# A change to a kernel

A Trainium2 kernel in raw Bass for eight cores. Each change is traced through the code before it is run; then its result is given, and at the end why.

## The inputs

From the reference program:

~~~python
D_MODEL = 2048
BATCH = 1
SEQ = 512
DEPTH = 2
DEC_BATCH = 8
DEC_SEQ = 4
PAST_LEN = 2048
PAGE_SIZE = 128
D_MIX = D_MODEL
HEAD_DIM = 64
D_ATT = D_MIX // 2
N_HEADS = D_ATT // HEAD_DIM
N_KV_HEADS = 4
GROUP = N_HEADS // N_KV_HEADS
D_KV = N_KV_HEADS * HEAD_DIM
WINDOW = 128
ROPE_THETA = 10000.0
D_POOL = D_MIX // 4
POOL_WINDOWS = (2, 4, 8, 16)
N_POOL_GROUPS = len(POOL_WINDOWS)
POOL_GROUP_DIM = D_POOL // N_POOL_GROUPS
POOL_HIST = max(POOL_WINDOWS) - 1
D_SGU = D_MIX - D_ATT - D_POOL
CHUNK = 128
N_SGU_HEADS = 4
SGU_HEAD_DIM = D_SGU // N_SGU_HEADS
SPLIT_SIZES = (D_ATT, D_KV, D_KV, D_ATT, D_POOL, D_POOL, D_SGU, D_SGU, D_SGU)
D_IN = sum(SPLIT_SIZES)
EPS = 1e-6
kernel_name = "hymba_swa_pool_sgu_step"
_drawn_inputs = setup_inputs
def setup_inputs(seed: int = 0) -> dict:
    key = jax.random.key(seed)
    ks = jax.random.split(key, 16)
    nrm = jax.random.normal
    win = min(WINDOW, PAST_LEN)
    return {
        "x_prompt": nrm(ks[0], (BATCH, SEQ, D_MODEL), jnp.float32),
        "x_sample": nrm(ks[1], (DEC_BATCH, DEC_SEQ, D_MODEL), jnp.float32),
        "cache_k": nrm(ks[2], (DEPTH, DEC_BATCH, win, N_KV_HEADS, HEAD_DIM), jnp.float32),
        "cache_v": nrm(ks[3], (DEPTH, DEC_BATCH, win, N_KV_HEADS, HEAD_DIM), jnp.float32),
        "state_pool": nrm(ks[4], (DEPTH, DEC_BATCH, POOL_HIST, D_POOL), jnp.float32),
        "w_in": nrm(ks[5], (DEPTH, D_MODEL, D_IN), jnp.float32) * D_MODEL ** -0.5,
        "w_out": nrm(ks[6], (DEPTH, D_MIX, D_MODEL), jnp.float32) * D_MIX ** -0.5,
        "norm_pre": 1.0 + 0.1 * nrm(ks[7], (DEPTH, D_MODEL), jnp.float32),
        "norm_post": 1.0 + 0.1 * nrm(ks[8], (DEPTH, D_MODEL), jnp.float32),
        "attn_sinks": 0.5 * nrm(ks[9], (DEPTH, N_HEADS), jnp.float32),
        "pool_w": nrm(ks[10], (DEPTH, N_POOL_GROUPS, POOL_GROUP_DIM, POOL_GROUP_DIM), jnp.float32) * POOL_GROUP_DIM ** -0.5,
        "pool_scale": 1.0 + 0.1 * nrm(ks[11], (DEPTH, D_POOL), jnp.float32),
        "sgu_ln_g": 1.0 + 0.1 * nrm(ks[12], (DEPTH, D_SGU), jnp.float32),
        "sgu_ln_b": 0.02 * nrm(ks[13], (DEPTH, D_SGU), jnp.float32),
        "sgu_w": nrm(ks[14], (DEPTH, N_SGU_HEADS, CHUNK, CHUNK), jnp.float32) * CHUNK ** -0.5,
        "sgu_b": 1.0 + 0.1 * nrm(ks[15], (DEPTH, N_SGU_HEADS, CHUNK), jnp.float32),
    }
def setup_inputs(seed=0):
    import zlib
    import numpy as np
    out = dict(_drawn_inputs(seed))
    spreads = {}
    factors = {'attn_sinks': 6.083, 'sgu_ln_b': 2.77}
    for name, (base, spread) in spreads.items():
        noise = np.random.default_rng([zlib.crc32(name.encode()), seed]).standard_normal(out[name].shape)
        drawn = base * np.exp(spread * noise) if base else spread * noise
        out[name] = __import__('jax').numpy.asarray(drawn.astype(out[name].dtype))
    for name, factor in factors.items():
        out[name] = (out[name] * factor).astype(out[name].dtype)
    return out
~~~

## The kernel

This version passes the check below. Parts that the changes do not touch are left out, as marked.

~~~python
from contextlib import ExitStack
import numpy as np
import concourse.bass as bass
from concourse import mybir
F32 = mybir.dt.float32
F32R = mybir.dt.float32r
ALU = mybir.AluOpType
ACT = mybir.ActivationFunctionType
AX_X = mybir.AxisListType.X
P = 128
CORES = 8
D = 2048
KT = D // P
DEPTH = 2
SEQ = 512
CB = SEQ // CORES
WIN = 128
HB = WIN // CB
DT = 4
HD = 64
NH, NKV, GROUP = 16, 4, 4
SCALE = HD ** -0.5
POOLW = (2, 4, 8, 16)
HIST = 15
# ... lines 25 to 29 left out
SMP = (NPRE + 1) * CB
NCOL = SMP + DT
F = (WIN, 2 * WIN)
SLOTS = (HB + 1, 1)
JG = (0, HB)
NF = tuple(NCOL - f for f in F)
NFMAX = NF[0]
KEYS = WIN + CB
PADH = HIST + 1
EXT = tuple(PADH + s * CB + PADH + DT for s in SLOTS)
VS_LEAD, XB_LEAD = CB, PADH
NB = 56
KV0, VS0, Q0, XB0, U0, GB0, GC0, GA0, OUT0 = 0, 4, 8, 16, 20, 24, 28, 32, 40
COL = {VS0: 4096, Q0: 0, XB0: 2560, U0: 3584, GB0: 3072, GC0: 4608, GA0: 1536}
KV_COLS = (1280, 1408, 1024, 1152)
OUT_ORDER = list(range(8, 16)) + list(range(0, 8))
HK = KT // 2
RAW1, RAW2 = 5, 10
# ... lines 48 to 60 stand in the diff
NTAB, NATT, NMIX, OUTS = 6, 4, 8, 6
def grouped(l, n):
    return l == DEPTH - 1 and n >= Q0
def group(n):
    return (n - Q0) // 4
def done_at(l, n):
    if not grouped(l, n):
        return n
    return n - n % 4 + 4 if GA0 <= n < OUT0 else n + 4
def unit_at(l, m, after):
    u, rest = divmod(m - after[l] - A0[l], UNIT_EVERY[l])
    return u if rest == 0 and 0 <= u < UNITS[l] else None
EVAC, GATE, GATED, MIXS = ([{} for _ in range(DEPTH)] for _ in range(4))
for _l in range(DEPTH):
    for _n in range(VS0, NB):
# ... lines 76 to 84 stand in the diff
_last = {}
for _i, _at in enumerate(SPLITS):
    _slot = (_i if _at[0] == 0 else 2 * (_at[1] - Q0) + _at[2]) % HS[_at[0]]
    WHERE[_at], SHARER[_at] = _slot, _last.get(_slot)
# ... lines 89 to 91 left out
def side_plan(l):
    plan = {}
    def at(n, k, key):
# ... lines 95 to 121 left out
def first_col(l, n):
    if n < VS0:
        return F[l] - WIN
    if VS0 <= n < Q0:
        return F[l] - VS_LEAD
    if XB0 <= n < U0:
        return F[l] - XB_LEAD
    return F[l]
# ... lines 130 to 133 left out
LANDS, BEFORE = {}, {}
_last, _uses = {}, {}
for _l in range(DEPTH):
# ... lines 137 to 139 left out
        LANDS[_at], BEFORE[_at] = (_slot, _uses.get(_slot, 0) + 1), _last.get(_slot)
# ... lines 141 to 146 left out
for _l in range(DEPTH):
    for _n, _k in sorted(PLANS[_l]):
# ... lines 149 to 152 left out
def program(nc, xt, w_units, cos_t, sin_t, mask_t, smask_t, inv_t, wmask_t, tri_t, ident_t, g_pre_t, g_post_t, g_row,
            kc, vc, kc_rows, vc_rows, state_t, sink_t, ssink_t, pool_w, pscale_t, ln_g, ln_b, wt_t, wts_t, bs_t,
            y_out, k_out, v_out, pool_out, vn_out, nk_s, nv_s):
    with ExitStack() as ctx:
        ctx.enter_context(nc.allow_non_contiguous_dma(reason="small parameters and the last columns of a few tiles"))
        def sb(name, shape, dt=F32):
            return ctx.enter_context(nc.sbuf_tensor(name, shape, dt))
        def sem(name):
            return ctx.enter_context(nc.semaphore(name))
# ... lines 162 to 164 left out
        w_hi, w_lo = ([sb(f"{n}{j}", [P, HK, P], F32R) for j in range(HS[0])] for n in ("w_hi", "w_lo"))
# ... lines 166 to 171 left out
        g_tok = sb("g_tok", [P, 2 * KT * (XB_LEAD + NF[1])])[0:NF[1], 0:D]
# ... lines 173 to 175 left out
        cos, sin, rms, acc = (sb(n, [P, NCOL]) for n in ("cos", "sin", "rms", "acc"))
# ... lines 177 to 183 left out
        ident, ones = sb("ident", [P, P]), sb("ones", [P, P])
        g_pre, g_post = sb("g_pre", [P, DEPTH * KT]), sb("g_post", [P, DEPTH * KT])
# ... lines 186 to 193 left out
        vz, krot = sb("vz", [P, 2, NCOL]), sb("krot", [P, 2, NCOL])
        ksw = sb("ksw", [P, 2, NCOL])
# ... lines 196 to 206 left out
        sms, ess = sb("sms", [NH, 6, NKV]), sb("ess", [NH, NKV])
        ext = [sb(f"ext{l}", [P, 4, EXT[l]]) for l in range(DEPTH)]
        win_a, win_b = sb("win_a", [P, EXT[0]]), sb("win_b", [P, EXT[0]])
        vsz = sb("vsz", [P, 4, VS_LEAD + NFMAX])
# ... lines 211 to 217 stand in the diff
        zl = sb("zl", [P, 2, NFMAX + XB_LEAD])
        rpost = sb("rpost", [P, NFMAX])
        sq = sb("sq", [P, 2, NCOL])
        w += [x[:, t:t + HK, 0:P] for t in (0, HK)] + [vn[:, 1:3, :].rearrange("p j (t c) -> p (j t) c", c=P)]
        mix_flat = mix[:, :, :].rearrange("p t n -> p (t n)")
        mixes = [mix[:, :, :], mix_flat[:, 0:KT * NF[1]].rearrange("p (t n) -> p t n", n=NF[1])]
        w += [mix_flat[:, KT * NF[1] + i * HK * P:KT * NF[1] + (i + 1) * HK * P].rearrange("p (t c) -> p t c", c=P) for i in range(2)]
        sq_flat = sq[:, :, :].rearrange("p e n -> p (e n)")
        y_tok = [v_tok[0:NF[1], 2 * q:2 * q + 2, :].rearrange("p e n -> p (e n)") for q in range(3)] + [zt[0:NF[1], :]]
        y_junk = sq[0:NF[1], :, :].rearrange("p e n -> p (e n)")[:, 0:4 * P]
        y_sums, y_inv = sb("y_sums", [P, 4]), sb("y_inv", [P, 3])
# ... lines 229 to 234 stand in the diff
        set_up, kv_used, half_used, z_ready, z_free, evac_done = (sem(n) for n in (
            "set_up", "kv_used", "half_used", "z_ready", "z_free", "evac_done"))
        k_swapped, q_swapped = sem("k_swapped"), sem("q_swapped")
        group_done, zt_ready, h2_hi_ready, h2_ready = sem("group_done"), sem("zt_ready"), sem("h2_hi_ready"), sem("h2_ready")
        lo_ready = sem("lo_ready")
        w_hi_ready, w_split, h_hi_ready, mix_hi_ready, mix_ready = (sem(n) for n in (
            "w_hi_ready", "w_split", "h_hi_ready", "mix_hi_ready", "mix_ready"))
        h_ready, sq_ready, acc_done, x_sum_done = sem("h_ready"), sem("sq_ready"), sem("acc_done"), sem("x_sum_done")
        yg_ready, upd_ready, x_ready, x_ready_v = sem("yg_ready"), sem("upd_ready"), sem("x_ready"), sem("x_ready_v")
        y_squared, y_total, y_rms, y_inv_ready, g_tok_in = (sem(n) for n in ("y_squared", "y_total", "y_rms", "y_inv_ready", "g_tok_in"))
        side_full = [sem(f"side_full{j}") for j in range(4)]
        side_free = [sem(f"side_free{j}") for j in range(4)]
        kv_raw, k_ready, kct_ready = sem("kv_raw"), sem("k_ready"), sem("kct_ready")
        max_ready, exp_ready, den_ready, norm_ready = (sem(n) for n in ("max_ready", "exp_ready", "den_ready", "norm_ready"))
# ... lines 249 to 255 stand in the diff
            eng.nop(nofuse=True)
        class Own:
            def __init__(self, eng, s):
                self.eng, self.s, self.n = eng, s, 0
            def mark(self, ins):
                ins.then_inc(self.s, 1)
                self.n += 1
            def settle(self):
                self.eng.wait_ge(self.s, self.n)
        class Sides:
            def __init__(self, eng, l):
                self.eng, self.l = eng, l
            def bank(self, *key):
                return B[SIDE[(self.l,) + key][0]]
# ... lines 270 to 279 left out
            def filled(self, ins, *key):
# ... lines 281 to 288 stand in the diff
            if n in (2, 3):
                eng.wait_ge(k_ready, l * 2 + n - 1)
# ... lines 291 to 323 left out
        def group_bank(n):
            return Z[group(n) % 2] if n < OUT0 else Z[group(n) - group(OUT0)]
# ... lines 326 to 330 left out
        def y_at(n):
            return mix[:, n, 0:NF[0]]
        @block.sync
        def _(sp):
            def load_tables():
                for dst, src in ((mask[:, :, :], mask_t), (smask[:, :], smask_t), (wmask[:, :, :], wmask_t), (tri[:, :], tri_t),
# ... lines 337 to 342 stand in the diff
            def load_pooling(l):
                c0 = EXT[l] - DT - HIST
                for dst, src in ((ext[l][:, :, c0:c0 + HIST], state_t[l]),
                                 (poolw[:, :, :], pool_w[l].rearrange("g c d -> c g d")), (pscale[:, :], pscale_t[l])):
                    sp.dma_start(dst, src).then_inc(mix_in, 16)
# ... lines 348 to 354 left out
            def load_x(t0, t1, q):
                sp.dma_start(x[:, t0:t1, :], xt[:, t0:t1, :]).then_inc(x_in[q], 16)
            def load_half(l, n, hf):
                slot, _ = LANDS[(l, n, hf)]
                before = BEFORE[(l, n, hf)]
                if before in SPLITS:
                    low_ready(sp, before)
                elif before:
# ... lines 363 to 369 stand in the diff
                for dst, src in ((v_out[l], vz[:, :, NCOL - DT - WIN:NCOL]), (k_out[l], krot[:, :, NCOL - DT - WIN:NCOL]),
                                 (nk_s[l], kc_rows[l, DT:WIN]), (nv_s[l], vc_rows[l, DT:WIN])):
                    sp.dma_start(dst, src).then_inc(out_done, 16)
            def write_rows(l):
                evacuated(sp, l, U0 - 1)
                sp.wait_ge(vn_ready, sum(SLOTS[:l + 1]) + l + 1)
                sp.dma_start(pool_out[l], ext[l][:, :, EXT[l] - DT - PADH - HIST:EXT[l]]).then_inc(out_done, 16)
                sp.dma_start(vn_out[l], vn[0:DT, 3, :]).then_inc(out_done, 16)
            for l in range(DEPTH):
                late = ((RAW1, RAW2)[l] + 1) // 2
                for n in range(NB):
                    if n == VS0 + 6 + late:
                        write_keys(l)
# ... lines 383 to 388 stand in the diff
                        load_pooling(0)
# ... lines 390 to 393 left out
                    if l == 0 and n == OUT0 + 3:
                        sp.wait_ge(gate_done, GC0 - GB0)
# ... lines 396 to 403 left out
                    if l == 0 and n == OUT0 + 8:
                        sp.wait_ge(gate_done, GA0 - GB0 + 1)
                        load_attention(1)
                    if l == DEPTH - 1 and n == OUT0 + 8:
                        sp.wait_ge(group_done, group(OUT0))
                        for r0, r1 in ((0, CB), (CB, NF[1])):
# ... lines 410 to 417 stand in the diff
                for r0, r1 in ((0, CB), (CB, NF[1])):
                    sp.dma_start(y_out[r0:r1, q * 4 * P:(q + 1) * 4 * P], x_tok[r0:r1, q * 4 * P:(q + 1) * 4 * P]).then_inc(y_done, 16)
            sp.wait_ge(y_done, 16 * 8)
            sp.wait_ge(out_done, 16 * OUTS * DEPTH)
        @block.tensor
        def _(pe):
            pe.wait_ge(set_up, 2)
            for l in range(DEPTH):
                side = Sides(pe, l)
                s, f, nf, ub = SLOTS[l], F[l], NF[l], UBASE[l]
                kv0 = f - WIN
# ... lines 429 to 542 left out
                def landed(n, hf):
                    if (l, n, hf) in SPLITS:
                        low_ready(pe, (l, n, hf))
                    else:
                        slot, use = LANDS[(l, n, hf)]
                        pe.wait_ge(w_landed[slot], 16 * use)
# ... lines 549 to 593 left out
                def mixers(i):
                    def rhs(part):
                        if part is not None:
                            return mixed(l, i, part)
                        return hs[:, 2 * i:2 * i + 2, :, 0:NFMAX // 2].rearrange("p a e n -> p e a n") if i < HK else mix_late[:, i - HK, :, :]
                    return rhs
                if l:
                    bank_read(pe, l - 1, NB - 1)
# ... lines 602 to 608 stand in the diff
                    for b in range(VS0):
                        mm = product(Z[b][:, 0:NCOL - kv0], n, k, kk * 4 + b, hf, columns(k, kv0))
# ... lines 611 to 647 left out
        def _(act):
# ... lines 649 to 665 stand in the diff
                    act.wait_ge(z_ready, n + 1)
                    if n - 2 >= VS0:
                        bank_read(act, 0, n - 2)
                    act.activation(zl[:, n % 2, 0:c], Z[n % NZ][:, c:2 * c], ACT.Copy).then_inc(lo_ready, 1)
            def split_mixer(l, i):
                act.wait_ge(gate_done, l * KT + i + 1)
                act.activation(mixed(l, i, 0), mixer(l, i), ACT.Copy).then_inc(mix_hi_ready, 1)
            for l in range(DEPTH):
                side = Sides(act, l)
                s, f, nf, ub = SLOTS[l], F[l], NF[l], UBASE[l]
                kv0 = f - WIN
                def root(key, dst, src):
                    side.wait_full(key, 0)
                    side.freed(act.activation(dst, src, ACT.Sqrt, bias=eps[:, 0:1]), key, 0)
# ... lines 680 to 684 left out
                def exps(u):
                    act.wait_ge(max_ready, ub + u + 1)
                    for hp in range(2):
                        act.activation(prob[:, u % 2, hp, :], prob[:, u % 2, hp, :], ACT.Exp, bias=sm[:, u % 2, 2, hp:hp + 1], scale=SCALE,
                                       accum_out=sm[:, u % 2, 4, hp:hp + 1])
                    act.activation(es[:, u % 2, :], sm[:, u % 2, 3, :], ACT.Exp).then_inc(exp_ready, 1)
                def normalise(u):
                    act.wait_ge(den_ready, ub + u + 1)
# ... lines 693 to 704 stand in the diff
                    for e in range(2):
                        o = side.bank("pv", u)[0:HD, 0:256].rearrange("p (i e q) -> p i e q", i=2, e=2)[:, :, e, :]
                        ins = act.activation(mixes[l][e * HD:(e + 1) * HD, 2 * g:2 * g + 2, j * CB:(j + 1) * CB], o, ACT.Copy)
                    side.freed(ins, "pv", u)
                def v_out_token(i):
# ... lines 710 to 712 left out
                    for e in (2 * i, 2 * i + 1):
                        if e <= s + HB:
                            size = min(P, SMP - kv0 - e * CB) if e < s + HB else DT
                            parts.append((e, size))
# ... lines 717 to 727 stand in the diff
                    act.activation(pst[:, 0, :], o[:, 0:NKV * NH], ACT.Copy)
                    side.freed(act.activation(pst[0:DT, 1, :], o[0:DT, NKV * NH:2 * NKV * NH], ACT.Copy), "spt", 0)
                def sample_attended():
                    side.wait_full("spv", 0)
                    for e in range(2):
# ... lines 733 to 743 stand in the diff
                        if t == 0:
                            act.wait_ge(g_in, 16)
                        if t in XCHUNKS:
                            act.wait_ge(x_in[XCHUNKS.index(t)], 16)
                        act.activation(hs[:, t, 0, :], x[:, t, :], ACT.Copy, scale=gain).then_inc(h_hi_ready, 1)
# ... lines 749 to 765 left out
                else:
                    root("xsum", rms[:, kv0:NCOL], side.bank("xsum", 0)[:, kv0:NCOL])
                    act.wait_ge(h_ready, (l + 1) * KT)
                    for t in range(0, KT, 4):
                        act.activation(h2[:, t:t + 4, 0, :], h[:, t:t + 4, WIN - XB_LEAD:], ACT.Copy).then_inc(h2_hi_ready, 1)
                    act.wait_ge(out_done, 16 * OUTS * l)
# ... lines 772 to 784 stand in the diff
                        act.wait_ge(group_done, q + 1)
                        if q:
                            act.wait_ge(z_ready, l * NB + Q0 + 4 * q)
                        c = NCOL - first_col(l, Q0 + 4 * q)
                        act.activation(zt[0:c, :], Z[q % 2][0:c, :], ACT.Copy).then_inc(zt_ready, 1)
                    if l and m % 4 == 0 and m > OUT0:
                        q = m // 4 - 1 - OUT0 // 4
# ... lines 792 to 800 stand in the diff
                        sample_attended()
# ... lines 802 to 823 stand in the diff
                    g = m - PM0[l]
# ... lines 825 to 844 left out
                    if m == done_at(l, OUT0) + 2:
                        act.activation(eps2[:, :], eps[:, :], ACT.Sqrt)
                    last = m == OUT0 + l
# ... lines 848 to 868 stand in the diff
                    act.wait_ge(y_total, 1)
                    act.activation(y_inv[0:nf, 1:2], y_inv[0:nf, 0:1], ACT.Sqrt, bias=eps[0:nf, 0:1], scale=1.0 / D).then_inc(y_rms, 1)
                    act.wait_ge(y_inv_ready, 1)
                    act.wait_ge(yg_ready, 3)
                    act.activation(y_tok[2], y_tok[2], ACT.Copy, scale=y_inv[0:nf, 2:3]).then_inc(y_scaled, 1)
        @block.vector
        def _(dve):
            own = Own(dve, own_v)
# ... lines 877 to 884 stand in the diff
                dve.tensor_tensor(mixed(l, i, 1), mixer(l, i), mixed(l, i, 0).bitcast(F32), ALU.subtract).then_inc(mix_ready, 1)
            def normalise_y(t):
                dve.scalar_tensor_tensor(y_at(t), y_at(t), g_post[:, t:t + 1], rpost[:, 0:NF[0]], ALU.mult, ALU.mult).then_inc(upd_ready, 1)
            for l in range(DEPTH):
                side = Sides(dve, l)
                s, f, nf, ub = SLOTS[l], F[l], NF[l], UBASE[l]
                kv0 = f - WIN
                ln_rows = [(j, P) for j in range(s)] + [(3, DT)]
                def evacuate(n):
                    c0 = first_col(l, n)
                    nc_ = NCOL - c0
# ... lines 896 to 911 left out
                    def scaled(dst, a, b):
                        return dve.tensor_tensor(dst, z[:, a - c0:b - c0], rms[:, a:b], ALU.mult)
                    if n < 2:
                        ins = scaled(vz[:, n, c0:NCOL], c0, NCOL)
                    elif n < Q0:
                        ins = scaled(vsz[:, n - VS0, 0:VS_LEAD + nf], c0, NCOL)
                    elif n < XB0:
# ... lines 919 to 923 left out
                        ins = queries(n, ALU.add)
                    elif n < U0:
                        g = n - XB0
                        scaled(ext[l][:, g, 0:SMP - c0], c0, SMP)
                        ins = scaled(ext[l][:, g, EXT[l] - DT:EXT[l]], SMP, NCOL)
# ... lines 929 to 935 stand in the diff
                    p0 = (t // 2 % 2) * HD
                    for e in range(2):
                        hh = (t % 2) * 2 + e
# ... lines 939 to 941 left out
                        ins = dve.tensor_tensor(q_smp[p0:p0 + HD, t // 4, hh, :], a, b, join)
                    return ins
                def turn_query(n):
                    dve.wait_ge(q_swapped, 4 * (n - Q0 + 1))
                    own.mark(dve.tensor_tensor(zz[:, :, 0:nf], zz[:, :, 0:nf], turn_t[:, :, f:NCOL], ALU.mult))
                    own.settle()
# ... lines 948 to 954 stand in the diff
                    dve.tensor_tensor(krot[:, t, c], krot[:, t, c], ksw[:, t, c], ALU.subtract).then_inc(k_ready, 1)
                def windows(g):
# ... lines 957 to 963 left out
                    src, shift = a, 1
# ... lines 965 to 975 left out
                def mask_weights(hh):
                    dve.wait_ge(mix_in, 16 * NMIX * (l + 1))
                    j = slice(JG[l], JG[l] + s)
                    dve.tensor_tensor(wt[:, hh, j, :], wt[:, hh, j, :], wmask[:, j, :], ALU.mult).then_inc(wt_ready, 1)
                    if hh == 3:
                        dve.tensor_tensor(wts[:, :, :], wts[:, :, :], tri[:, :].unsqueeze(1).broadcast_to((DT, 4, DT)), ALU.mult).then_inc(wt_ready, 1)
# ... lines 982 to 986 left out
                def maxima(u):
                    g, j = divmod(u, s)
                    c = sm[:, u % 2, :, :]
                    side.wait_full("sc", u)
                    apart(dve)
                    for hp in range(2):
                        ins = dve.tensor_tensor_reduce(prob[:, u % 2, hp, :], side.bank("sc", u)[:, hp * KEYS:(hp + 1) * KEYS], mask[:, JG[l] + j, :],
                                                       1.0, NEG, ALU.add, ALU.max, c[:, 0, hp:hp + 1])
                    side.freed(ins, "sc", u)
                    side.wait_read("sc", u)
                    own.mark(dve.scalar_tensor_tensor(c[:, 2, :], c[:, 0, :], -SCALE, sink[:, g, :], ALU.mult, ALU.min))
                    own.settle()
                    dve.tensor_tensor(c[:, 3, :], c[:, 2, :], sink[:, g, :], ALU.subtract).then_inc(max_ready, 1)
                def denominators(u):
                    c = sm[:, u % 2, :, :]
                    dve.wait_ge(exp_ready, ub + u + 1)
                    own.mark(dve.tensor_tensor(c[:, 1, :], c[:, 4, :], es[:, u % 2, :], ALU.add))
                    own.settle()
                    dve.reciprocal(c[:, 5, :], c[:, 1, :]).then_inc(den_ready, 1)
# ... lines 1006 to 1020 left out
                def sample_probs():
                    dve.wait_ge(sexp_ready, l + 1)
                    own.mark(dve.tensor_tensor(sms[:, 1, :], sms[:, 4, :], ess[:, :], ALU.add))
                    own.settle()
                    own.mark(dve.reciprocal(sms[:, 5, :], sms[:, 1, :]))
                    own.settle()
# ... lines 1027 to 1047 stand in the diff
                        dve.wait_ge(h_hi_ready, t + 1)
                        if t == 0:
                            dve.wait_ge(g_in, 16)
                        dve.scalar_tensor_tensor(hs[:, t, 1, :], x[:, t, :], g_pre[:, t:t + 1], hs[:, t, 0, :].bitcast(F32), ALU.mult,
                                                 ALU.subtract).then_inc(h_ready, 1)
                        if t in SPLIT_AFTER:
                            split(0, *divmod(SPLIT_AFTER.index(t), 2))
# ... lines 1055 to 1061 stand in the diff
                    for step in range(KT + 3):
                        if step < KT:
# ... lines 1064 to 1084 left out
                own.settle()
                if l:
                    for t in range(0, KT, 4):
# ... lines 1088 to 1105 stand in the diff
                        turn_query(m - 1)
                    if VS0 < m <= VS0 + 2:
                        turn_key(m - VS0 - 1)
# ... lines 1109 to 1125 stand in the diff
                        side.wait_read(*(("lns", 0) if j == 3 else ("ln", j)))
                        apart(dve)
                        own.mark(dve.bn_stats(stats[0:p, j, :], vn[0:p, j, :]))
                        own.settle()
                        ins = dve.bn_aggr(mv[0:p, j, :], stats[0:p, j, :])
# ... lines 1131 to 1139 left out
                    if r in range(len(ln_rows)):
# ... lines 1141 to 1143 left out
                        own.settle()
                        v = vn[0:p, j, :]
# ... lines 1146 to 1158 stand in the diff
                        split_mixer(l, i)
                    for n in GATED[l].get(m, ()):
# ... lines 1161 to 1165 left out
                    for n in EVAC[l].get(m, ()):
                        if GC0 <= n < GA0:
                            hh = n - GC0
# ... lines 1169 to 1176 left out
                        dve.tensor_tensor(y_at(n - OUT0), zl[:, n % 2, 0:nf], Z[n % NZ][:, 0:nf], ALU.add).then_inc(evac_done, 1)
                        if 1 <= n - OUT0 < KT - 1:
                            add_square(1, n - OUT0, 0, nf)
                    if l and m % 4 == 0 and m > OUT0:
                        q = m // 4 - 1 - OUT0 // 4
                        dve.wait_ge(y_squared, q + 1)
# ... lines 1183 to 1190 stand in the diff
                    side.wait_read("ysum", 0)
                    own.mark(dve.reciprocal(rpost[:, 0:nf], rms[:, 0:nf]))
                    own.settle()
            nf = NF[-1]
            dve.wait_ge(y_rms, 1)
            dve.reciprocal(y_inv[0:nf, 2:3], y_inv[0:nf, 1:2]).then_inc(y_inv_ready, 1)
# ... lines 1197 to 1222 left out
    t, kk = (np.arange(NH) % DT)[:, None], np.arange(WIN + DT)[None, :]
# ... lines 1224 to 1226 left out
    src, dst = r[:, None, None], np.arange(CB)[None, None, :]
# ... lines 1228 to 1289 left out
        own = {k: np.ascontiguousarray(v) for k, v in {**lay_out(c, a), **tables(c)}.items()}
# ... lines 1291 to 1306 left out
~~~

## The check

Each version is built for the chip and then run in the instruction-level simulator with its race detector on. The run must end, and the outputs must be finite and agree with the reference within bounds. A version can fail by a data race, a semaphore race, a deadlock, NaN or inf, wrong values, a read of memory that it has not written, or a refusal by the build. The simulator fills memory that was never written with NaN and refuses most reads of bytes that still belong to an earlier tile.

## Change 1, to the kernel above

~~~diff
--- before.py
+++ after.py
@@ -48,13 +48,14 @@
 HS = (3, 5)
 LEAD = (1, 2)
 NZ = 4
-A0, S0, PM0 = (16, 20), (24, 30), (24, 26)
-WIN_AT, MASK_AT, BN_AT, STD_AT, LN_AT = ((20, 1), (21, 2)), (24, 20), (16, 12), (20, 15), ((24, 1), (25, 2))
+A0, S0, PM0 = (16, 20), (16, 22), (24, 26)
+WIN_AT, MASK_AT, BN_AT, STD_AT, LN_AT = ((19, 1), (21, 2)), 7, (16, 12), (20, 15), ((23, 1), (25, 2))
 UNIT_EVERY, EXP_AT, DEN_AT, TURN_AT, VALUE_AT, OUT_AT = (1, 2), (0, 1), (0, 2), (1, 3), (2, 5), (2, 6)
-GATES = (2, 4)
+GATES = 4
+SILU_AT = (OUT0 - 12, 0)
 UNITS = tuple(NKV * s for s in SLOTS)
 UBASE = (0, UNITS[0])
-XCHUNKS = (0, 1, 4, 8, 12, KT)
+XCHUNKS = (0, 1, 2, 4, 8, 12, KT)
 SPLIT_AFTER = (0, 3, 7, 11, 13, 15)
 WARM = (16, 5, 16)
 ADDS = 2 * KT - 3
@@ -76,9 +77,10 @@
         if _n < OUT0 or not grouped(_l, _n):
             EVAC[_l].setdefault(done_at(_l, _n), []).append(_n)
         if GB0 <= _n < OUT0:
-            GATE[_l].setdefault(done_at(_l, _n) + 1, []).append(_n)
-            GATED[_l].setdefault(min(done_at(_l, _n) + 2 - _l, OUT0 + _l), []).append(_n)
-            MIXS[_l].setdefault(min(done_at(_l, _n) + 3 - _l, OUT0 + _l), []).append(_n - GB0)
+            _g = max(done_at(_l, _n) + 2 - _l, SILU_AT[_l] + _n - GB0 if _n < GC0 else 0)
+            GATE[_l].setdefault(max(done_at(_l, _n) + 1, SILU_AT[_l]), []).append(_n)
+            GATED[_l].setdefault(min(_g, OUT0 + _l), []).append(_n)
+            MIXS[_l].setdefault(min(_g + 1, OUT0 + _l), []).append(_n - GB0)
 STEPS = [done_at(l, NB - 4) + 4 - 3 * l for l in range(DEPTH)]
 SPLITS = [(l, n, hf) for l in range(DEPTH) for n in range(NB) for hf in range(2) if l == 0 or grouped(l, n)]
 WHERE, SHARER = {}, {}
@@ -211,7 +213,7 @@
         vn = sb("vn", [P, 4, FEAT])
         stats, mv, rstd = sb("stats", [P, 4, 6]), sb("mv", [P, 4, 2]), sb("rstd", [P, 4])
         sgt = sb("sgt", [P, 2, NFMAX])
-        zr, th2 = (sb(n, [P, 2, NFMAX]) for n in ("zr", "th2"))
+        zr = sb("zr", [P, GATES, NFMAX])
         zz = sb("zz", [P, 2, NFMAX + XB_LEAD])
         with ExitStack() as second:
             zt = second.enter_context(nc.sbuf_tensor("zt", [P, 4 * P], F32))
@@ -229,6 +231,7 @@
         Z = [ctx.enter_context(nc.psum_tensor(f"z{j}", [P, 512], F32)) for j in range(NZ)]
         B = [ctx.enter_context(nc.psum_tensor(f"side{j}", [P, 512], F32)) for j in range(4)]
         x_in = [sem(f"x_in{q}") for q in range(len(XCHUNKS) - 1)]
+        w_first, hi_first, lo_first = sem("w_first"), sem("hi_first"), sem("lo_first")
         w_landed = [sem(f"w_landed{j}") for j in range(RAW2)]
         tab_in, rot_in, ident_in, g_in, att_in, mix_in, out_done, y_done = (sem(n) for n in (
             "tab_in", "rot_in", "ident_in", "g_in", "att_in", "mix_in", "out_done", "y_done"))
@@ -249,7 +252,7 @@
         smax_ready, sexp_ready, sprob_ready = sem("smax_ready"), sem("sexp_ready"), sem("sprob_ready")
         wt_ready, pooled_ready = sem("wt_ready"), sem("pooled_ready")
         var_ready, std_ready, vn_ready = sem("var_ready"), sem("std_ready"), sem("vn_ready")
-        gate_th, gate_done = sem("gate_th"), sem("gate_done")
+        silu_ready, gate_done = sem("silu_ready"), sem("gate_done")
         own_v, y_scaled = sem("own_v"), sem("y_scaled")
         block = ctx.enter_context(nc.Block())
         def apart(eng):
@@ -281,8 +284,8 @@
                 ins.then_inc(side_full[SIDE[(self.l,) + key][0]], 1)
             def freed(self, ins, *key):
                 ins.then_inc(side_free[SIDE[(self.l,) + key][0]], 1)
-        def gate_slot(v, l, n):
-            return v[:, :, :].rearrange("p a n -> p (a n)")[:, n % GATES[l] * NF[l]:(n % GATES[l] + 1) * NF[l]]
+        def gate_slot(l, n):
+            return zr[:, n % GATES, 0:NF[l]]
         def gate_tile(n):
             return n - GA0 if n >= GA0 else n - GB0 + 8
         def evacuated(eng, l, n):
@@ -337,6 +340,10 @@
                                  (inv[:, :, :].rearrange("p g n -> p (g n)"), inv_t.rearrange("g n -> (g n)").partition_broadcast(P)),
                                  (g_post[:, :], g_post_t)):
                     sp.dma_start(dst, src).then_inc(tab_in, 16)
+            def load_turn():
+                sp.dma_start(cos[:, :], cos_t).then_inc(rot_in, 16)
+                sp.dma_start(sin[:, :], sin_t).then_inc(rot_in, 16)
+                sp.dma_start(ident[:, :], ident_t).then_inc(ident_in, 16)
             def load_attention(l):
                 for dst, src in ((kct[:, :, 0:WIN], kc[l]), (cv[:, :], vc[l]), (sink[:, :, :], sink_t[l]), (ssink[:, :], ssink_t[l])):
                     sp.dma_start(dst, src).then_inc(att_in, 16)
@@ -363,7 +370,13 @@
                     used(sp, *before)
                 elif slot >= RAW2 - 2:
                     sp.wait_ge(x_ready, KT)
-                sp.dma_start(w[slot], w_units[l, n, :, hf * HK * P:(hf + 1) * HK * P].rearrange("p (t c) -> p t c", c=P)).then_inc(w_landed[slot], 16)
+                src = w_units[l, n, :, hf * HK * P:(hf + 1) * HK * P].rearrange("p (t c) -> p t c", c=P)
+                if (l, n, hf) == (0, 0, 0):
+                    sp.dma_start(w[slot][:, 0:VS0, :], src[:, 0:VS0, :]).then_inc(w_first, 16)
+                    load_x(XCHUNKS[1], XCHUNKS[2], 1)
+                    sp.dma_start(w[slot][:, VS0:HK, :], src[:, VS0:HK, :]).then_inc(w_landed[slot], 16)
+                    return
+                sp.dma_start(w[slot], src).then_inc(w_landed[slot], 16)
             def write_keys(l):
                 evacuated(sp, l, 1)
                 evacuated(sp, l, 3)
@@ -383,6 +396,7 @@
                     if n == GB0 + 4 + late:
                         write_rows(l)
                     if l == 0 and n == VS0:
+                        load_turn()
                         load_tables()
                         load_attention(0)
                     if l == 0 and n == VS0 + 2:
@@ -410,8 +424,9 @@
                             sp.dma_start(g_tok[r0:r1, :], g_row.partition_broadcast(r1 - r0)).then_inc(g_tok_in, 16)
                     for hf in range(2):
                         m = 2 * n + hf
-                        if l == 0 and m + 1 < len(XCHUNKS):
-                            load_x(XCHUNKS[m], XCHUNKS[m + 1], m)
+                        c = m + (m > 0)
+                        if l == 0 and c + 1 < len(XCHUNKS):
+                            load_x(XCHUNKS[c], XCHUNKS[c + 1], c)
                         load_half(l, n, hf)
             for i, q in enumerate((3, 0, 1, 2)):
                 sp.wait_ge(x_ready_v, i + 1)
@@ -602,7 +617,12 @@
                 keep_warm(WARM[2 * l])
                 for k in range(KT):
                     (n, hf), kk = divmod(k // 2, 2), k % 2
-                    if kk == 0:
+                    if l == 0 and k < 2:
+                        if k == 0:
+                            pe.wait_ge(lo_first, 1)
+                        else:
+                            landed(n, hf)
+                    elif kk == 0:
                         landed(n, hf)
                     side_jobs(KV0, k)
                     pe.wait_ge(h_ready, l * KT + k + 1)
@@ -649,17 +669,19 @@
             act.dma_start(g_pre[:, :], g_pre_t).then_inc(g_in, 16)
             act.wait_ge(set_up, 2)
             act.activation(eps2[:, :], eps[:, :], ACT.Sqrt)
-            act.dma_start(ident[:, :], ident_t).then_inc(ident_in, 16)
-            act.dma_start(cos[:, :], cos_t).then_inc(rot_in, 16)
-            act.dma_start(sin[:, :], sin_t).then_inc(rot_in, 16)
             def split(l, n, hf):
                 if (l, n, hf) not in SPLITS:
                     return
                 slot, use = LANDS[(l, n, hf)]
+                c = 0
+                if (l, n, hf) == (0, 0, 0):
+                    act.wait_ge(w_first, 16)
+                    c = VS0
+                    act.activation(w_hi[0][:, 0:c, :], w[slot][:, 0:c, :], ACT.Copy).then_inc(hi_first, 1)
                 act.wait_ge(w_landed[slot], 16 * use)
                 if SHARER[(l, n, hf)]:
                     used(act, *SHARER[(l, n, hf)])
-                act.activation(w_hi[WHERE[(l, n, hf)]][:, :, :], w[slot], ACT.Copy).then_inc(w_hi_ready, 1)
+                act.activation(w_hi[WHERE[(l, n, hf)]][:, c:HK, :], w[slot][:, c:HK, :], ACT.Copy).then_inc(w_hi_ready, 1)
             def second_sum(l, n):
                 if dual(l, n):
                     c = NCOL - first_col(0, n)
@@ -693,12 +715,18 @@
                     for hp in range(2):
                         ins = act.activation(prob[:, u % 2, hp, :], prob[:, u % 2, hp, :], ACT.Copy, scale=sm[:, u % 2, 5, hp:hp + 1])
                     ins.then_inc(norm_ready, 1)
-                def swapped(n):
-                    nc_ = NCOL - first_col(l, n)
+                def swap_query(n):
                     act.wait_ge(z_free, duals(n))
                     for q in range(4):
                         a, b = q * 32, (q ^ 1) * 32
-                        act.activation(zz[a:a + 32, 1, 0:nc_], zz[b:b + 32, 0, 0:nc_], ACT.Copy).then_inc(q_swapped, 1)
+                        act.activation(zz[a:a + 32, 1, 0:nf], zz[b:b + 32, 0, 0:nf], ACT.Copy).then_inc(q_swapped, 1)
+                def swap_key(t):
+                    act.wait_ge(kv_raw, l * VS0 + 3 + t)
+                    if l:
+                        act.wait_ge(k_ready, 2 * l)
+                    for q in range(4):
+                        a, b = q * 32, (q ^ 1) * 32
+                        act.activation(ksw[a:a + 32, t, kv0:NCOL], krot[b:b + 32, t, kv0:NCOL], ACT.Copy).then_inc(k_swapped, 1)
                 def attended(u):
                     g, j = divmod(u, s)
                     side.wait_full("pv", u)
@@ -717,11 +745,12 @@
                     for e, size in parts:
                         ins = act.activation(v_tok[0:size, e, :], o[0:size, (e % 2) * 256:(e % 2 + 1) * 256], ACT.Copy)
                     side.freed(ins, "vt", i)
-                def sample_exps():
+                def sample_exps(part):
                     act.wait_ge(smax_ready, l + 1)
-                    for g in range(NKV):
+                    for g in (2 * part, 2 * part + 1):
                         act.activation(ps[:, g, :], ps[:, g, :], ACT.Exp, bias=sms[:, 2, g:g + 1], scale=SCALE, accum_out=sms[:, 4, g:g + 1])
-                    act.activation(ess[:, :], sms[:, 3, :], ACT.Exp).then_inc(sexp_ready, 1)
+                    if part:
+                        act.activation(ess[:, :], sms[:, 3, :], ACT.Exp).then_inc(sexp_ready, 1)
                 def sample_probs_out():
                     side.wait_full("spt", 0)
                     o = side.bank("spt", 0)
@@ -733,11 +762,9 @@
                         o = side.bank("spv", 0)[0:HD, 0:NKV * NH].rearrange("p (i e t) -> p i e t", e=2, t=DT)[:, :, e, :]
                         ins = act.activation(mixes[l][e * HD:(e + 1) * HD, 0:8, nf - DT:nf], o, ACT.Copy)
                     side.freed(ins, "spv", 0)
-                def tanh(n):
+                def silu(n):
                     evacuated(act, l, n)
-                    if n >= GB0 + GATES[l]:
-                        act.wait_ge(gate_done, l * KT + n - GB0 - GATES[l] + 1)
-                    act.activation(gate_slot(th2, l, n), gate_slot(zr, l, n), ACT.Tanh, scale=0.5).then_inc(gate_th, 1)
+                    act.activation(gate_slot(l, n), gate_slot(l, n), ACT.Silu).then_inc(silu_ready, 1)
                 for t in range(KT):
                     gain = g_pre[:, l * KT + t:l * KT + t + 1]
                     if l == 0:
@@ -772,13 +799,11 @@
                 for n in range(VS0):
                     act.wait_ge(z_ready, l * NB + n + 1)
                     dst = vz[:, n, kv0:NCOL] if n < 2 else krot[:, n - 2, kv0:NCOL]
-                    if n >= 2:
-                        for q in range(4):
-                            a, b = q * 32, (q ^ 1) * 32
-                            act.activation(ksw[a:a + 32, n - 2, kv0:NCOL], Z[n][b:b + 32, 0:NCOL - kv0], ACT.Copy).then_inc(k_swapped, 1)
                     act.activation(dst, Z[n][:, 0:NCOL - kv0], ACT.Copy).then_inc(kv_raw, 1)
                     if l == 0 and n == 1:
-                        root("xsum", rms[:, kv0:NCOL], side.bank("xsum", 0)[:, kv0:NCOL])
+                        split(l, VS0 + 1, 0)
+                if l == 0:
+                    root("xsum", rms[:, kv0:NCOL], side.bank("xsum", 0)[:, kv0:NCOL])
                 for m in range(VS0, STEPS[l]):
                     if l and m % 4 == 0 and Q0 < m <= OUT0:
                         q = group(m) - 1
@@ -792,9 +817,11 @@
                         act.wait_ge(group_done, group(m))
                         if q:
                             act.wait_ge(y_squared, q)
-                        act.activation(y_junk, group_bank(m - 4)[0:nf, :], ACT.Square, scale=0.5, accum_out=y_sums[0:nf, q:q + 1]).then_inc(y_squared, 1)
-                    if l == 0:
+                        act.activation(y_junk, group_bank(m - 4)[0:nf, :], ACT.Square, accum_out=y_sums[0:nf, q:q + 1]).then_inc(y_squared, 1)
+                    if l == 0 and m > VS0:
                         split(l, m + LEAD[l], 0)
+                    if l == 0 and Q0 < m <= XB0:
+                        swap_query(m - 1)
                     if m == S0[l] + 6:
                         sample_probs_out()
                     if m == S0[l] + 7:
@@ -802,22 +829,26 @@
                     if m == VS0 + 1:
                         for i in range((s + HB + 2) // 2):
                             v_out_token(i)
-                    for stage, after in ((attended, OUT_AT), (exps, EXP_AT)):
+                    for stage, after in ((exps, EXP_AT), (attended, OUT_AT)) if l == 0 else ((attended, OUT_AT), (exps, EXP_AT)):
                         u = unit_at(l, m, after)
                         if u is not None:
                             stage(u)
+                    u = unit_at(l, m, DEN_AT)
+                    if l == 0 and u is not None:
+                        normalise(u)
                     if l:
                         split(l, m + LEAD[l], 0)
                     if l or m != OUT0:
                         split(l, m + LEAD[l], 1)
-                    u = unit_at(l, m, DEN_AT)
-                    if u is not None:
+                    if VS0 <= m < VS0 + 2:
+                        swap_key(m - VS0)
+                    if l and u is not None:
                         normalise(u)
                     u = unit_at(l, m, TURN_AT)
                     if u is not None:
                         probs_out(u)
-                    if m == S0[l] + 2:
-                        sample_exps()
+                    if S0[l] + 2 <= m < S0[l] + 4:
+                        sample_exps(m - S0[l] - 2)
                     if m == VS0 + 3:
                         evacuated(act, l, 3)
                         act.activation(kct[:, :, WIN:WIN + DT], krot[:, :, SMP:NCOL], ACT.Copy).then_inc(kct_ready, 1)
@@ -848,21 +879,19 @@
                     for i in () if last else MIXS[l].get(m, ()):
                         split_mixer(l, i)
                     for n in GATE[l].get(m, ()):
-                        tanh(n)
+                        silu(n)
                     for i in MIXS[l].get(m, ()) if last else ():
                         split_mixer(l, i)
                     if l == 0 and m == OUT0:
                         split(l, m + LEAD[l], 1)
                     for n in EVAC[l].get(m, ()):
                         second_sum(l, n)
-                        if l == 0 and Q0 <= n < XB0:
-                            swapped(n)
                     for n in [n for n in EVAC[l].get(m, ()) if n >= OUT0]:
                         i = n - OUT0
                         evacuated(act, l, n)
                         if i >= 3:
                             act.wait_ge(acc_done, l * ADDS + KT - 1 + i - 2)
-                        act.activation(acc[:, 0:nf] if i == 0 else sq[:, i % 2, 0:nf], y_at(i), ACT.Square, scale=0.5).then_inc(sq_ready, 1)
+                        act.activation(acc[:, 0:nf] if i == 0 else sq[:, i % 2, 0:nf], y_at(i), ACT.Square).then_inc(sq_ready, 1)
                 if l < DEPTH - 1:
                     root("ysum", rms[:, 0:nf], side.bank("ysum", 0)[:, 0:nf])
                 else:
@@ -877,8 +906,13 @@
             def split(l, n, hf):
                 at = (l, n, hf)
                 if at in SPLITS:
+                    c = 0
+                    if at == (0, 0, 0):
+                        c = VS0
+                        dve.wait_ge(hi_first, 1)
+                        dve.tensor_tensor(w_lo[0][:, 0:c, :], w[LANDS[at][0]][:, 0:c, :], w_hi[0][:, 0:c, :].bitcast(F32), ALU.subtract).then_inc(lo_first, 1)
                     dve.wait_ge(w_hi_ready, SPLITS.index(at) + 1)
-                    dve.tensor_tensor(w_lo[WHERE[at]][:, :, :], w[LANDS[at][0]], w_hi[WHERE[at]][:, :, :].bitcast(F32), ALU.subtract
+                    dve.tensor_tensor(w_lo[WHERE[at]][:, c:HK, :], w[LANDS[at][0]][:, c:HK, :], w_hi[WHERE[at]][:, c:HK, :].bitcast(F32), ALU.subtract
                                       ).then_inc(w_split, 1)
             def split_mixer(l, i):
                 dve.wait_ge(mix_hi_ready, l * KT + i + 1)
@@ -929,7 +963,7 @@
                     elif n < GB0:
                         ins = scaled(mixes[l][:, 12 + n - U0, 0:nf], c0, NCOL)
                     else:
-                        ins = scaled(gate_slot(zr, l, n), c0, NCOL)
+                        ins = scaled(gate_slot(l, n), c0, NCOL)
                     ins.then_inc(evac_done, 1)
                 def queries(n, join):
                     t = n - Q0
@@ -948,7 +982,7 @@
                     queries(n, ALU.subtract).then_inc(evac_done, 1)
                 def turn_key(t):
                     c = slice(kv0, NCOL)
-                    dve.wait_ge(kv_raw, l * VS0 + 3 + t)
+                    dve.wait_ge(k_swapped, 4 * (2 * l + t + 1))
                     own.mark(dve.tensor_tensor(krot[:, t, c], krot[:, t, c], cosr[:, c], ALU.mult))
                     own.mark(dve.tensor_tensor(ksw[:, t, c], ksw[:, t, c], sinr[:, c], ALU.mult))
                     own.settle()
@@ -1027,21 +1061,20 @@
                     dve.tensor_tensor(ps[:, :, :], ps[:, :, :], sms[:, 5, :].unsqueeze(2).broadcast_to((NH, NKV, WIN + DT)),
                                       ALU.mult).then_inc(sprob_ready, 1)
                 def gate(n):
-                    o, a = mixes[l][:, gate_tile(n), 0:nf], gate_slot(zr, l, n)
-                    dve.wait_ge(gate_th, l * KT + n - GB0 + 1)
+                    o, a = mixes[l][:, gate_tile(n), 0:nf], gate_slot(l, n)
+                    dve.wait_ge(silu_ready, l * KT + n - GB0 + 1)
                     if n < GC0:
                         side.wait_read("pm", n - GB0)
                     elif n == GA0:
                         side.wait_read("pv", UNITS[l] - 1)
                         side.wait_read("spv", 0)
                     apart(dve)
-                    own.mark(dve.scalar_tensor_tensor(a, gate_slot(th2, l, n), 1.0, a, ALU.add, ALU.mult))
                     if GC0 <= n < GA0:
                         hh = n - GC0
                         side.wait_read("sg", hh)
                         apart(dve)
                         own.mark(dve.tensor_tensor(o, o, sgt[:, hh % 2, 0:nf], ALU.mult))
-                    own.settle()
+                        own.settle()
                     dve.tensor_tensor(o, o, a, ALU.mult).then_inc(gate_done, 1)
                 if l == 0:
                     for t in range(KT):
@@ -1055,7 +1088,7 @@
                         if t >= 2:
                             add_square(0, t - 1, kv0, NCOL)
                     add_square(0, KT - 1, kv0, NCOL)
-                    for m in range(len(SPLIT_AFTER), 2 * VS0 + 2):
+                    for m in range(len(SPLIT_AFTER), 2 * VS0 + 3):
                         split(l, *divmod(m, 2))
                     dve.wait_ge(rot_in, 32)
                 else:
@@ -1088,18 +1121,19 @@
                         dve.wait_ge(h2_hi_ready, t // 4 + 1)
                         dve.tensor_tensor(h2[:, t:t + 4, 1, :], h[:, t:t + 4, WIN - XB_LEAD:], h2[:, t:t + 4, 0, :].bitcast(F32),
                                           ALU.subtract).then_inc(h2_ready, 1)
+                if l == 0:
+                    split(l, VS0 + 1, 1)
                 for n in range(2):
                     evacuate(n)
-                if l == 0:
-                    split(l, VS0 + 1, 0)
-                    split(l, VS0 + 1, 1)
                 dve.wait_ge(att_in, 16 * NATT * (l + 1))
                 if l == 0:
                     dve.wait_ge(tab_in, 16 * NTAB)
-                    own.mark(dve.tensor_scalar(g_post[:, :], g_post[:, :], 0.5, None, ALU.mult))
                 own.mark(dve.tensor_scalar(sink[:, :, :], sink[:, :, :], -1.0, None, ALU.mult))
                 own.mark(dve.tensor_scalar(ssink[:, :], ssink[:, :], -1.0, None, ALU.mult))
                 for m in range(VS0, STEPS[l]):
+                    v = unit_at(l, m, (0, 0))
+                    if l == 0 and v is not None:
+                        maxima(v)
                     if l == 0 and m > VS0:
                         split(l, m + LEAD[l], 0)
                     if l == 0 and Q0 < m <= XB0:
@@ -1109,17 +1143,18 @@
                     u = unit_at(l, m, DEN_AT)
                     if l and u is not None:
                         denominators(u)
-                    v = unit_at(l, m, (0, 0))
-                    if v is not None:
+                    if l and v is not None:
                         maxima(v)
+                    if l == 0 and u is not None:
+                        denominators(u)
                     if l:
                         split(l, m + LEAD[l], 0)
                     g = (m - WIN_AT[l][0]) / WIN_AT[l][1]
                     if g in range(4):
                         windows(int(g))
-                    g = m - MASK_AT[l]
-                    if 0 <= g < 4:
-                        mask_weights(g)
+                    if m == MASK_AT:
+                        for hh in range(4):
+                            mask_weights(hh)
                     r = m - BN_AT[l]
                     if 0 <= r < len(ln_rows):
                         j, p = ln_rows[r]
@@ -1146,13 +1181,11 @@
                         own.mark(dve.scalar_tensor_tensor(v, v, mv[0:p, j, 0:1], lnp[0:p, 0, :], ALU.subtract, ALU.mult))
                         own.settle()
                         dve.scalar_tensor_tensor(v, v, rstd[0:p, j:j + 1], lnp[0:p, 1, :], ALU.mult, ALU.add).then_inc(vn_ready, 1)
-                    if l == 0 and u is not None:
-                        denominators(u)
                     if l or m > VS0 and m != OUT0:
                         split(l, m + LEAD[l], 1)
                     if m == S0[l] + 1:
                         sample_maxima()
-                    if m == S0[l] + 3:
+                    if m == S0[l] + 4:
                         sample_probs()
                     last = m == OUT0 + l
                     for i in () if last else MIXS[l].get(m, ()):
@@ -1183,8 +1216,7 @@
                         dve.wait_ge(g_tok_in, 32)
                         if q == 3:
                             dve.tensor_reduce(y_inv[0:nf, 0:1], y_sums[0:nf, :], AX_X, ALU.add).then_inc(y_total, 1)
-                        dve.scalar_tensor_tensor(y_tok[q], group_bank(m - 4)[0:nf, :], 0.5, g_tok[:, q * 4 * P:(q + 1) * 4 * P], ALU.mult,
-                                                 ALU.mult).then_inc(yg_ready, 1)
+                        dve.tensor_tensor(y_tok[q], group_bank(m - 4)[0:nf, :], g_tok[:, q * 4 * P:(q + 1) * 4 * P], ALU.mult).then_inc(yg_ready, 1)
                     if m == S0[l]:
                         sample_read()
                 if l < DEPTH - 1:
~~~

### Trace

1. Hunks in order.
 - Constants: S0 becomes (16, 22), MASK_AT 7, GATES 4, SILU_AT (28, 0); WIN_AT and LN_AT shift; XCHUNKS gains 2.
 - Schedule dicts: GATE is rebuilt with SILU_AT, GATED and MIXS from `_g`.
 - Buffers: th2 goes, and zr becomes [P, 4, NFMAX].
 - Semaphores: w_first, hi_first and lo_first are new; silu_ready replaces gate_th.
 - SP: load_turn moves cos, sin and ident to the sync queue; unit (0,0,0) lands in two DMAs; x chunks are renumbered.
 - PE: k=0 waits lo_first.
 - ACT: split in two parts, swap_query, swap_key, sample_exps in two parts, silu, root moved, stages reordered.
 - DVE: split in two parts, gate without the tanh product, splits of unit 5 earlier, maxima first, mask_weights all at m=7, the 0.5 factors gone.

2. Split of the first unit. `(n, hf), kk = divmod(k // 2, 2), k % 2` gives k=0 unit (0,0), kk=0, blocks 0..3, and k=1 blocks 4..7. ACT waits w_first 16, copies blocks 0:4 and increments hi_first. DVE waits hi_first 1, writes w_lo blocks 0:4 and increments lo_first. PE at k=0 waits lo_first 1, which covers both halves of those blocks; k=1 goes through `landed`, that is, the later increments. w_landed[slot] still gets 16 once. This is ordered.

3. x chunks. m=0 gives c=0, rows 0:1. Inside load_half, chunk 1 is rows 1:2. m=1 gives c=2 (2:4), m=2 c=3 (4:8), m=3 c=4 (8:12), m=4 c=5 (12:16), and m=5 c=6 fails `c + 1 < len(XCHUNKS)` as 7 < 7. Six chunks match six x_in semaphores, and `if t in XCHUNKS` waits at t = 0, 1, 2, 4, 8, 12. None is missing.

4. load_turn: can rot_in be starved? SP reaches n=4 after issuing halves 0 to 7. If slots turn over every RAW1=5 halves, half 7 waits for the low split of half 2, which needs no PE progress with three w_hi slots. DVE's `dve.wait_ge(rot_in, 32)` follows its split of half 10, whose load SP issues at n=5, after load_turn. The landing formula is left out, but the printed order shows no cycle.

5. Early splits of unit 5. ACT splits (5,0) after its copy of Z[1], and DVE splits it before rot_in. ACT splits (5,1) at m=4, sharing a slot with half 8, which PE must have used; that needs Z[0] free. DVE now splits (5,1) before `evacuate(0)`. If bank_read of a KV bank waited on evac_done this would lock, but its lines are left out. ACT's raw copy, `act.activation(dst, Z[n][:, 0:NCOL - kv0], ACT.Copy).then_inc(kv_raw, 1)`, suggests that kv_raw frees the bank. No verdict rests here.

6. swap_key. It waits kv_raw l*4+3+t, so krot tile t is complete, and for l=1 k_ready 2, so the layer 0 readers of ksw are done. DVE waits `k_swapped, 4 * (2 * l + t + 1)` before it overwrites krot. Four copies per t and two t per layer match that count.

7. Gate slots in layer 0. GB0=24, GC0=28, GA0=32, OUT0=40. GATE is max(n+1, 28): n = 24..27 are all at 28, then 28 at 29, 29 at 30. silu_ready therefore rises in order of n. evacuate(28) at m=28 reuses slot 0 of n=24; gate(24) is in GATED[28], and the GATED loop precedes the EVAC loop. n=29..31 follow the same way. zr has no overwrite problem.

8. Does the gate order still agree with the counters? In layer 0, `_g = max(done_at + 2, 28 + n - 24 if n < 28 else 0)`:
 - n=24: 28; n=25: 29; n=26: 30; n=27: max(29, 31) = 31.
 - n=28: max(30, 0) = 30; n=29: 31; n=30: 32.
 So GATED[28]=[24], [29]=[25], [30]=[26, 28], [31]=[27, 29]. MIXS is one later: [29]=[0], [30]=[1], [31]=[2, 4], [32]=[3, 5]. Tile 28 now overtakes tile 27, while every wait counts by index.

9. Run m=28 to 31. `dve.tensor_tensor(o, o, a, ALU.mult).then_inc(gate_done, 1)` gives gate_done 1 after m=28, 2 after m=29, and 4 after m=30 (tiles 24, 25, 26, 28).
 - ACT m=29 and m=30: mixers 0 and 1 wait gate_done 1 and 2; mix_hi_ready reaches 2.
 - ACT m=31: mixer 2 waits gate_done 3, met, so mix_hi_ready is 3. Then mixer 4 runs `act.wait_ge(gate_done, l * KT + i + 1)`, that is 5. The count is 4.
 - DVE m=31: `for i in () if last else MIXS[l].get(m, ())` comes before `for n in GATED[l].get(m, ())`. split_mixer(2) passes at mix_hi_ready 3. split_mixer(4) runs `dve.wait_ge(mix_hi_ready, l * KT + i + 1)`, that is 5. The count is 3.
 The fifth gate_done increment is gate(27), in GATED[31], which sits behind that DVE wait.

10. Can another instruction supply either count? In the printed code gate_done is incremented only by gate on DVE, and mix_hi_ready only by split_mixer on ACT. The passing order needs exactly one increment per index, so extra hidden ones would break its counts. `last` is m == 40 for l=0, so it does not alter m=31. ScalarE and VectorE queues are strict FIFO, as the Trainium skill's PSUM page states, so gate(27) cannot pass the blocked wait. Even if ACT got past mixer 4, mix_hi_ready would be only 4, and mixer 3 comes at ACT m=32.

11. Remaining places. In layer 1, SILU_AT 0 gives _g = max(done_at + 1, n - 24), always done_at + 1, so the order there is monotone. mask_weights at m=7 waits for all eight mix_in loads; part of that issue point is left out, but by step 4's slots SP can run to about n=11 by then. Dropping the four 0.5 factors (g_post, two Square scales, the final product) goes with Silu replacing the doubled product. Space in zr equals the old zr plus th2.

12. Weighing. The cycle at m=31 of layer 0 holds on every schedule: ACT waits gate_done 5, DVE waits mix_hi_ready 5, and each is owed by the other engine behind its own wait. The unseen bank_read in step 5 could only stop the run earlier in the same way. No certain race precedes it. The forecast is a hang.

Verdict before the run: it deadlocks (chance of passing: 4 in 100).

### Result

The version deadlocked.

~~~text
DeadlockException: Deadlock detected!
simulate(): machine quiescent with 43 timeline(s) still parked — deadlock:
  core 0 I-2200: parked on SemWait { wait: SyncWait { sync_type: semaphore, id: 141, ant_name: Some("w_split"), wait_mode: sem_ge_imm, wait_value: Some(67), wait_reg: None }, receive_overhead_ns: 29 }
  core 0 I-2218: parked on DeviceA
~~~

## Trying a fix

Steps 8 to 10 name the fault. DVE has made splits up to (0, 32, 1), which is `w_split` 66, before `split_mixer(4)` at m=31 stops it. The wanted 67 is (0, 33, 0), due at m=32. The message is cut after that wait.

~~~diff
--- before.py
+++ after.py
@@ -78,5 +78,5 @@
             EVAC[_l].setdefault(done_at(_l, _n), []).append(_n)
         if GB0 <= _n < OUT0:
-            _g = max(done_at(_l, _n) + 2 - _l, SILU_AT[_l] + _n - GB0 if _n < GC0 else 0)
+            _g = max(done_at(_l, _n) + 2 - _l, min(SILU_AT[_l] + _n - GB0, done_at(_l, GC0) + 2 - _l) if _n < GC0 else 0)
             GATE[_l].setdefault(max(done_at(_l, _n) + 1, SILU_AT[_l]), []).append(_n)
             GATED[_l].setdefault(min(_g, OUT0 + _l), []).append(_n)
~~~

`GATED[0][30]` becomes 26, 27, 28 and `MIXS[0][31]` becomes 2, 3, 4. Five gates are then done before m=31, and both counters follow the tile index. Tile 28 keeps its place, so `sgt` is not held longer; slot 3 of `zr` is read before tile 31 fills it. Layer 1 is unchanged and no space is added. The risk is a later fault that the deadlock hid, in the moved sample work or in layer 1. Chance of passing: 83 in 100.

The patched version passed the check.

The pass confirms that index order ends the deadlock and that layer 1, which the failing version did not finish, meets the check; the patched version was not run on a chip. It cures the fault. It gives up part of the one-tile-per-step spread of gates 24 to 27: gate 27 joins gates 26 and 28 at m = 30, and mixer 3 joins mixers 2 and 4 at m = 31. The claim about how long `sgt` is held rests partly on left-out lines.

## Why change 1 failed

The rule comes from the code: `gate_done` and `mix_hi_ready` are bare counts, while each wait names an index. An item that runs ahead of a lower index is counted in its place, and its own index is not reached until a further item has run; here that item, the lower gate(27), stands behind the wait.

Before the change, `done_at(_l, _n) + 2 - _l` rose by one per tile in layer 0, which kept that order.

A chip would hang too: the waits are the program's own, and the Trainium skill's PSUM page calls the ScalarE and VectorE queues strict FIFO.

The trace in hindsight. The verdict of a deadlock was right, and steps 8 and 9 decided it.

Steps 4, 5 and 11 leaned on left-out lines (landing slots, `bank_read`, the issue point of some `mix_in` loads). In layer 0, reaching m = 31 shows that none of these stopped the run earlier, including the early split of (5, 1) before `evacuate(0)`. The layer 1 order in step 11 was run to its end in the patched version, which passed.

To carry over. When a change reschedules some items of a sequence whose waits are index plus one on a shared counter, list the new step of every item across the boundary between moved and unmoved ones, and check that the order still rises by index.
